# A change to a kernel

A Trainium2 kernel in Tile for eight cores. Each change is traced through the code before it is run; then its result is given, and at the end why.

## The inputs

From the reference program:

~~~python
D_MODEL = 2048
BATCH = 1
SEQ = 512
DEPTH = 1
CHUNK = 64
D_MIX = D_MODEL
D_LRU = D_MIX // 2
D_POOL = D_MIX - D_LRU
LRU_HEADS = 16
LRU_HEAD_DIM = D_LRU // LRU_HEADS
CONV_WIDTH = 4
LRU_C = 8.0
POOL_WINDOWS = (2, 4, 8, 16)
POOL_GROUPS = len(POOL_WINDOWS)
POOL_GROUP_DIM = D_POOL // POOL_GROUPS
D_FF = ((8 * D_MODEL + 3 * 256 - 1) // (3 * 256)) * 256
N_MOD = 6
EPS = 1e-6
kernel_name = "hybrid_rglru_pool_swiglu_adaln"
_drawn_inputs = setup_float32
def setup_float32(seed: int = 0) -> dict:
    key = jax.random.key(0)
    ks = jax.random.split(key, 24)
    f32 = jnp.float32
    nrm = lambda k, shape, s: jax.random.normal(k, shape, f32) * s
    a0 = jax.random.uniform(ks[12], (DEPTH, D_LRU), f32, 0.9, 0.999)
    s0 = a0 ** (1.0 / LRU_C)
    lam = jnp.log(s0) - jnp.log1p(-s0)
    return {
        "x": nrm(ks[0], (BATCH, SEQ, D_MODEL), 1.0),
        "c": nrm(ks[1], (BATCH, D_MODEL), 1.0),
        "w_ada": nrm(ks[2], (DEPTH, D_MODEL, N_MOD * D_MODEL), 0.5 * D_MODEL ** -0.5),
        "b_ada": nrm(ks[3], (DEPTH, N_MOD * D_MODEL), 0.02),
        "g_norm_mix": 1.0 + nrm(ks[4], (DEPTH, D_MODEL), 0.05),
        "w_in": nrm(ks[5], (DEPTH, D_MODEL, 2 * D_LRU + D_POOL), D_MODEL ** -0.5),
        "w_conv": nrm(ks[6], (DEPTH, CONV_WIDTH, D_LRU), CONV_WIDTH ** -0.5),
        "b_conv": nrm(ks[7], (DEPTH, D_LRU), 0.02),
        "w_rg_a": nrm(ks[8], (DEPTH, LRU_HEADS, LRU_HEAD_DIM, LRU_HEAD_DIM), LRU_HEAD_DIM ** -0.5),
        "b_rg_a": nrm(ks[9], (DEPTH, D_LRU), 0.02),
        "w_rg_i": nrm(ks[10], (DEPTH, LRU_HEADS, LRU_HEAD_DIM, LRU_HEAD_DIM), LRU_HEAD_DIM ** -0.5),
        "b_rg_i": nrm(ks[11], (DEPTH, D_LRU), 0.02),
        "lru_lambda": lam,
        "w_pool": nrm(ks[13], (DEPTH, POOL_GROUPS, POOL_GROUP_DIM, POOL_GROUP_DIM), POOL_GROUP_DIM ** -0.5),
        "ls_pool": 1.0 + nrm(ks[14], (DEPTH, POOL_GROUPS, POOL_GROUP_DIM), 0.1),
        "w_out": nrm(ks[15], (DEPTH, D_MIX, D_MODEL), D_MIX ** -0.5),
        "g_norm_ffn": 1.0 + nrm(ks[16], (DEPTH, D_MODEL), 0.05),
        "w_ffn_gate": nrm(ks[17], (DEPTH, D_MODEL, D_FF), D_MODEL ** -0.5),
        "w_ffn_up": nrm(ks[18], (DEPTH, D_MODEL, D_FF), D_MODEL ** -0.5),
        "w_ffn_down": nrm(ks[19], (DEPTH, D_FF, D_MODEL), D_FF ** -0.5),
        "g_norm_final": 1.0 + nrm(ks[20], (D_MODEL,), 0.05),
    }
def setup_float32(seed=0):
    import zlib
    import numpy as np
    out = dict(_drawn_inputs(seed))
    spreads = {}
    factors = {'g_norm_mix': 3.609,
     'b_conv': 4.122,
     'b_rg_a': 25.373,
     'b_rg_i': 8.0,
     'ls_pool': 2.951,
     'g_norm_ffn': 3.991}
    for name, (base, spread) in spreads.items():
        noise = np.random.default_rng([zlib.crc32(name.encode()), seed]).standard_normal(out[name].shape)
        drawn = base * np.exp(spread * noise) if base else spread * noise
        out[name] = __import__('jax').numpy.asarray(drawn.astype(out[name].dtype))
    for name, factor in factors.items():
        out[name] = (out[name] * factor).astype(out[name].dtype)
    return out
def setup_inputs():
    return {k: jnp.asarray(v).astype(jnp.bfloat16) for k, v in setup_float32(0).items()}
~~~

## The kernel

This version passes the check below.

~~~python
import ml_dtypes
import numpy as np
import concourse.bass as bass
from concourse import mybir
CORES = ("core_a", "core_b", "hbm")
F = mybir.ActivationFunctionType
A = mybir.AluOpType
BF = mybir.dt.bfloat16
F32 = mybir.dt.float32
EPS = 1e-6
def input_shard_spec():
    last = (None, CORES)
    return {
        "g_norm_mix": last,
        "g_norm_ffn": last,
        "w_conv": (None, None, CORES),
        "b_conv": last,
        "b_rg_a": last,
        "b_rg_i": last,
        "lru_lambda": last,
        "w_rg_a": (None, CORES, None, None),
        "w_rg_i": (None, CORES, None, None),
        "w_out": (None, None, CORES),
        "w_ffn_gate": (None, None, CORES),
        "w_ffn_up": (None, None, CORES),
        "w_ffn_down": (None, None, CORES),
        "g_norm_final": (CORES,),
    }
def pool_bands():
    out = np.zeros((8, 128, 272), np.float32)
    s = np.arange(128)[:, None]
    t = np.arange(128)[None, :]
    for r in range(8):
        w = 2 ** (r // 2 + 1)
        inside = (s <= t) & (s > t - w)
        out[r, :, 0:128] = inside / np.minimum(t + 1, w) - (s == t)
        out[r, :, 128:256] = inside / w - (s == t)
        t2 = np.arange(16)[None, :] + 128
        out[r, :, 256:272] = (s > t2 - w) / w
    return out.astype(ml_dtypes.bfloat16)
def kernel(tc, ins, outs):
    nc = tc.nc
    out = outs[0][0]
    T = 256
    K = 1024
    band_dram = nc.inline_tensor(pool_bands(), name="pool_bands")
    ident_dram = nc.inline_tensor(np.eye(128).astype(ml_dtypes.bfloat16), name="ident128")
    dve, act, pe, pool, sp = nc.vector, nc.scalar, nc.tensor, nc.gpsimd, nc.sync
    E = mybir.EngineType
    X = mybir.AxisListType.X
    with tc.sbuf_pool(name="keep", bufs=1) as keep, \
         tc.sbuf_pool(name="r1", bufs=1) as r1, \
         tc.sbuf_pool(name="r2", bufs=1) as r2p, \
         tc.sbuf_pool(name="r3", bufs=1) as r3, \
         tc.sbuf_pool(name="r4", bufs=1) as r4, \
         tc.psum_pool(name="ps", bufs=8) as psp, \
         tc.manual_schedule(engines={E.PE, E.Activation, E.DVE, E.Pool, E.SP}):
        def ps_tile(dtype=F32):
            return psp.tile([128, 512 if dtype == F32 else 1024], dtype, tag="ps", name="ps")
        def kt(shape, dtype, name, bufs=None):
            return keep.tile(shape, dtype, name=name, tag=name, bufs=bufs)
        place = {"xrb": 40 * K, "hst": 40 * K + 2112}
        at = 40 * K + 2112 + 2048
        for n, b in (("xc", 1024), ("gr", 1024), ("gl", 1024), ("tr", 1024), ("ti", 1024), ("a", 1024), ("tn", 1024), ("xcb", 512), ("x1", 1024), ("sq2", 512), ("x1b2", 512)):
            place[n] = at
            at += 2 * b
        place["xn"] = place["tr"]
        def et(shape, dtype, name, bufs=None):
            if name in place:
                return r2p.tile(shape, dtype, name=name, tag=name, bufs=bufs, offset=place[name])
            return kt(shape, dtype, name, bufs)
        st1g = kt([128, 8, 4], F32, "st1g")
        s2g = kt([128, 8, 2], F32, "s2g")
        hg = [r1.tile([128, 8, 2, T], BF, name=f"hg{c}", offset=8 * K * c) for c in range(2)]
        yg = [r2p.tile([128, 8, 2, T], BF, name=f"yg{c}", offset=8 * K * c) for c in range(2)]
        sg = [kt([128, 8, 2], F32, f"sg{c}") for c in range(2)]
        zg = [kt([128, 8, 2, T], BF, f"zg{c}") for c in range(2)]
        def meet(shared, n):
            return tc.collective(replica_groups=[list(range(8))], shared_outs=[t[:] for t in shared], sems=n)
        AG3 = "R p f -> S p R f"
        AG4 = "R p j f -> S p R j f"
        first = meet([st1g, s2g, *hg, *yg, *sg, *zg], 10)
        cc = first.__enter__()
        sems = list(cc.sems)
        def gather(dst, src, pat):
            s = sems.pop(0)
            cc.remote_dma_broadcast_einops(dst[:], src[:], remote_sem=s, repeat=pat)
            cc.wait_inc(s, 16, acquire=[dst[:]])
        DEPTH = 3
        queued = []
        sync_dep = mybir.DependencyInfo(mybir.DependencyClass.Sync, mybir.DependencyReason.DATA)
        def load(o, i):
            d = sp.dma_start(out=o, in_=i)
            if len(queued) >= DEPTH:
                tc.add_manual_dep(d.ins, queued[-DEPTH].ins.name, sync_dep, reason="queue depth")
            queued.append(d)
        wo = r4.tile([128, 16, 256], BF, name="wo", offset=0)
        wov = ins["w_out"][0].rearrange("(k p) m -> p k m", p=128)
        def load_wo(k):
            load(wo[:, k:k + 4, :], wov[:, k:k + 4, :])
        crow = kt([16, 128], BF, "crow")
        prow = kt([20, 128], BF, "prow")
        ident = kt([128, 128], BF, "ident")
        wpl = r3.tile([128, 8, 256], BF, name="wpl", offset=0)
        wplv = ins["w_pool"][0].rearrange("g (h c) d -> c (g h) d", c=128)
        act.dma_start(out=crow[:], in_=ins["c"][0].rearrange("(j p) -> j p", p=128))
        act.dma_start(out=ident[:], in_=ident_dram[:, :])
        act.dma_start(out=wpl[:, 0:4], in_=wplv[:, 0:4])
        pool.dma_start(out=prow[0:4, :], in_=ins["w_conv"][0])
        for i, n in enumerate(("b_conv", "b_rg_a", "b_rg_i", "lru_lambda")):
            (pool if i % 2 else act).dma_start(out=prow[4 + i:5 + i, :], in_=ins[n][:, :])
        act.dma_start(out=prow[8:10, :], in_=ins["g_norm_mix"][0].rearrange("(j p) -> j p", p=128))
        act.dma_start(out=prow[10:12, :], in_=ins["g_norm_ffn"][0].rearrange("(j p) -> j p", p=128))
        pool.dma_start(out=prow[12:20, :], in_=ins["ls_pool"][0].rearrange("g (j p) -> (g j) p", p=128))
        pid = sp.partition_id()
        xs = kt([128, 4, 256], BF, "xs")
        load(xs[:], ins["x"][0].rearrange("(t p) (r m) -> p t r m", p=128, r=8)[:, :, bass.ds(pid, 1), :].rearrange("p t r m -> p t (r m)"))
        badar = kt([6, 256], BF, "badar")
        bview = ins["b_ada"][0].rearrange("(t r m) -> t r m", t=6, r=8)
        sp.dma_start(out=badar[:], in_=bview[:, bass.ds(pid, 1), :].rearrange("t r m -> t (r m)"))
        aview = ins["w_ada"][0].rearrange("(k p) (t r m) -> p k t r m", p=128, t=6, r=8)
        def load_ada(t):
            if t == 5:
                w = kt([128, 16, 256], BF, "ada5")
            else:
                w = r2p.tile([128, 16, 256], BF, name="ada", tag="ada", bufs=3, offset=16 * K)
            for k in range(0, 16, 4):
                load(w[:, k:k + 4, :], aview[:, k:k + 4, t, bass.ds(pid, 1), :].rearrange("p k r m -> p k (r m)"))
            return w
        ada = {1: load_ada(1), 0: load_ada(0)}
        win = [r1.tile([128, 16, 128], BF, name=f"win{c}", offset=16 * K + 4 * K * c) for c in range(3)]
        wiv = ins["w_in"][0].rearrange("(k p) (c r m) -> p k c r m", p=128, c=3, r=8)
        def load_win(c):
            for k in range(0, 16, 4):
                load(win[c][:, k:k + 4, :], wiv[:, k:k + 4, c, bass.ds(pid, 1), :].rearrange("p k r m -> p k (r m)"))
        load_win(0)
        wra = kt([128, 128], BF, "wra")
        wri = kt([128, 128], BF, "wri")
        pool.memset(wra[:], 0.0)
        pool.memset(wri[:], 0.0)
        for h in range(2):
            q = slice(64 * h, 64 * h + 64)
            sp.dma_start(out=wra[q, q], in_=ins["w_rg_a"][0, h])
            sp.dma_start(out=wri[q, q], in_=ins["w_rg_i"][0, h])
        load_win(1)
        band = kt([128, 272], BF, "band")
        sp.dma_start(out=band[:], in_=band_dram[bass.ds(pid, 1), :, :].rearrange("r p t -> p (r t)"))
        load_win(2)
        load_wo(8)
        load_wo(12)
        load(wpl[:, 4:8], wplv[:, 4:8])
        ada[2] = load_ada(2)
        load_wo(0)
        load_wo(4)
        ada[4] = load_ada(4)
        ada[3] = load_ada(3)
        bgt2 = kt([1, 256], BF, "bgt2")
        sp.dma_start(out=bgt2[:], in_=bview[5:6, bass.ds(pid, 1), :].rearrange("t r m -> t (r m)"))
        gfr = kt([1, 256], BF, "gfr")
        sp.dma_start(out=gfr[:], in_=ins["g_norm_final"][:].rearrange("(o m) -> o m", o=1))
        guv = [ins[n][0].rearrange("(k p) f -> p k f", p=128) for n in ("w_ffn_gate", "w_ffn_up")]
        gu = []
        for k in range(0, 16, 2):
            g = r1.tile([128, 2, 1408], BF, name=f"gu{k}", offset=2816 * (14 - k))
            load(g[:, :, 0:704], guv[0][:, k:k + 2, :])
            load(g[:, :, 704:1408], guv[1][:, k:k + 2, :])
            gu += [g[:, 0, :], g[:, 1, :]]
        ada[5] = load_ada(5)
        dn = kt([128, 8, 5, 256], BF, "dn")
        dnh = kt([64, 8, 256], BF, "dnh")
        dv = ins["w_ffn_down"][0].rearrange("(r f) d -> r f d", r=8)
        load(dnh[:], dv[:, 640:704].rearrange("r p d -> p r d"))
        for r in range(8):
            load(dn[:, r], dv[r, 0:640].rearrange("(j p) d -> p j d", p=128))
        ones = kt([128, 128], BF, "ones")
        epst = kt([128, 1], F32, "epst")
        xrb = et([128, 515], F32, "xrb")
        dve.memset(epst[:], EPS)
        dve.memset(ones[:], 1.0)
        dve.memset(xrb[:, 0:3], 0.0)
        warm = kt([128, 1], F32, "warm")
        act.activation(warm[:], epst[:], F.Tanh)
        pt = ps_tile(BF)
        pe.transpose(pt[:, 0:16], crow[:, :], ident[0:16, 0:16])
        pcc = kt([128, 16], F32, "pcc")
        dve.tensor_copy(pcc[:], pt[:, 0:16])
        cth = kt([128, 16], F32, "c_th")
        cact = kt([128, 16], BF, "cact")
        act.activation(cth[:], pcc[:], F.Tanh, scale=0.5)
        dve.scalar_tensor_tensor(cth[:], cth[:], 1.0, pcc[:], op0=A.add, op1=A.mult)
        dve.tensor_scalar(cact[:], cth[:], 0.5, None, op0=A.mult)
        pt = ps_tile(BF)
        for j in range(2):
            pe.transpose(pt[:, 6 * j:6 * j + 6], badar[:, 128 * j:128 * j + 128], ident[0:6, 0:6])
        bada = kt([128, 2, 6], F32, "bada")
        dve.tensor_copy(bada[:].rearrange("p j t -> p (j t)"), pt[:, 0:12])
        pt = ps_tile(BF)
        pe.transpose(pt[:, 0:20], prow[:, :], ident[0:20, 0:20])
        pc = kt([128, 20], F32, "pc")
        dve.tensor_copy(pc[:], pt[:, 0:20])
        wcv = [pc[:, i:i + 1] for i in range(4)]
        bconv, lam = pc[:, 4:5], pc[:, 7:8]
        sm = kt([128, 16], F32, "sm")
        ab, e, w1, d, eq, ls, s4, n4, ha, hi = [sm[:, i:i + 1] for i in range(10)]
        dve.scalar_tensor_tensor(ab, lam, -1.0, lam, op0=A.mult, op1=A.min)
        ssq = kt([128, 4], F32, "ssq")
        junk = kt([128, 256], BF, "junk", bufs=2)
        act.activation(e, ab, F.Exp)
        act.activation(w1, e, F.Ln, bias=1.0)
        for t in range(4):
            dve.scalar_tensor_tensor(junk[:], xs[:, t, :], 1.0, xs[:, t, :], op0=A.mult, op1=A.mult, accum_out=ssq[:, t:t + 1])
        gather(st1g, ssq, AG3)
        xsT = kt([128, 2, 512], BF, "xsT")
        for j in range(2):
            p = ps_tile(BF)
            for t in range(4):
                pe.transpose(p[:, 128 * t:128 * t + 128], xs[:, t, 128 * j:128 * j + 128], ident[:])
            act.activation(xsT[:, j, :], p[:, 0:512], F.Copy)
        def rstd_rows(stat, n):
            r = kt([128, 4], F32, "rrow", bufs=3)
            dve.tensor_reduce(r[:, 0:n], stat[:].rearrange("p r t -> p t r"), axis=X, op=A.add)
            act.activation(r[:, 0:n], r[:, 0:n], F.Sqrt, scale=1.0 / 2048, bias=epst[:])
            dve.reciprocal(r[:, 0:n], r[:, 0:n])
            p = ps_tile()
            for i in range(n):
                g = kt([128, 128], BF, "diag", bufs=4)
                dve.tensor_scalar(g[:], ident[:], r[:, i:i + 1], None, op0=A.mult)
                pe.matmul(p[:, 128 * i:128 * i + 128], ones[:], g[:], start=True, stop=True)
            return p
        mod = kt([128, 2, 6], F32, "mod")
        gs1 = kt([128, 2], F32, "gs1")
        xn = et([128, 2, 512], F32, "xn")
        hb = [kt([128, 2, T], BF, f"hb{c}") for c in range(2)]
        def ada_cols(t):
            p = ps_tile()
            for k4 in range(0, 16, 4):
                for j in range(2):
                    for k in range(k4, k4 + 4):
                        pe.matmul(p[:, j:j + 1], ada[t][:, k, 128 * j:128 * j + 128], cact[:, k:k + 1], start=k == 0 and j == 0, stop=k == 15 and j == 1)
            dve.tensor_tensor(mod[:, :, t], p[:, 0:2], bada[:, :, t], op=A.add)
        def warm_pe(n):
            p = ps_tile()
            for i in range(n):
                pe.matmul(p[:, 0:256], ones[:], xsT[:, 0, 0:256], start=True, stop=True)
        def norm_in(c):
            for j in range(2):
                dve.tensor_tensor(xn[:, j, T * c:T * c + T], xsT[:, j, T * c:T * c + T], rows[:, T * c:T * c + T], op=A.mult)
        def modulate_in(c):
            for j in range(2):
                dve.tensor_scalar(hb[c][:, j, :], xn[:, j, T * c:T * c + T], gs1[:, j:j + 1], mod[:, j, 0:1], op0=A.mult, op1=A.add)
            gather(hg[c], hb[c], AG4)
        ada_cols(1)
        dve.scalar_tensor_tensor(gs1[:], mod[:, :, 1], 1.0, pc[:, 8:10], op0=A.add, op1=A.mult)
        dve.tensor_scalar(d, e, 1.0, -1.0, op0=A.add, op1=A.add)
        dve.tensor_scalar(eq, d, 0.0, None, op0=A.is_equal)
        dve.tensor_tensor(d, d, eq, op=A.add)
        dve.reciprocal(d, d)
        dve.tensor_tensor(w1, w1, d, op=A.mult)
        dve.tensor_tensor(w1, w1, eq, op=A.add)
        dve.tensor_tensor(w1, w1, e, op=A.mult)
        dve.tensor_scalar(ls, lam, 0.0, None, op0=A.min)
        dve.tensor_tensor(ls, ls, w1, op=A.subtract)
        dve.tensor_scalar(s4, ls, 4.0, None, op0=A.mult)
        dve.tensor_scalar(n4, ls, -4.0, None, op0=A.mult)
        dve.tensor_scalar(ha, pc[:, 5:6], 0.5, None, op0=A.mult)
        dve.tensor_scalar(hi, pc[:, 6:7], 0.5, None, op0=A.mult)
        rows = rstd_rows(st1g, 4)
        act.activation(warm[:], epst[:], F.Tanh)
        norm_in(0)
        ada_cols(0)
        modulate_in(0)
        norm_in(1)
        warm_pe(16)
        hst = et([128, 512], F32, "hst")
        xpt = kt([128, 4, 128], BF, "xpt")
        yt = [kt([128, 2, T], BF, f"yt{c}") for c in range(2)]
        def ft(n, dt=F32):
            return et([128, T], dt, n, bufs=2)
        def hk(c, k):
            return hg[c][:, k // 2, k % 2, :]
        def mix(c):
            lo = 3 + T * c
            pr, pg = ps_tile(), ps_tile()
            for k in range(16):
                pe.matmul(pr[:, 0:T], win[0][:, k, :], hk(c, k), start=k == 0, stop=k == 15)
            act.activation(xrb[:, lo:lo + T], pr[:, 0:T], F.Copy)
            xc, xcb = ft("xc"), ft("xcb", BF)
            act.activation(xc[:], pr[:, 0:T], F.Identity, scale=wcv[3], bias=bconv)
            for i in (2, 1, 0):
                dve.scalar_tensor_tensor(xc[:], xrb[:, lo - 3 + i:lo - 3 + i + T], wcv[i], xc[:], op0=A.mult, op1=A.add)
            dve.tensor_copy(xcb[:], xc[:])
            if c == 0:
                modulate_in(1)
            for k in range(16):
                pe.matmul(pg[:, 0:T], win[1][:, k, :], hk(c, k), start=k == 0, stop=k == 15)
            q = ps_tile()
            pe.matmul(q[:, 0:T], wra[:], xcb[:], start=True, stop=True)
            pe.matmul(q[:, T:2 * T], wri[:], xcb[:], start=True, stop=True)
            tr, ti, a, tn, gr, gl = [ft(n) for n in ("tr", "ti", "a", "tn", "gr", "gl")]
            act.activation(gr[:], pg[:, 0:T], F.Copy)
            act.activation(gl[:], gr[:], F.Square)
            pool.tensor_scalar(gl[:], gl[:], 0.044715 * 0.7978845608028654, 0.7978845608028654, op0=A.mult, op1=A.add)
            pool.tensor_tensor(gl[:], gl[:], gr[:], op=A.mult)
            act.activation(tr[:], q[:, 0:T], F.Tanh, scale=0.5, bias=ha)
            act.activation(a[:], tr[:], F.Exp, scale=s4, bias=s4)
            act.activation(tn[:], tr[:], F.Tanh, scale=n4, bias=n4)
            act.activation(ti[:], q[:, T:2 * T], F.Tanh, scale=0.5, bias=hi)
            act.activation(gl[:], gl[:], F.Tanh)
            dve.tensor_tensor(tr[:], a[:], a[:], op=A.mult)
            dve.scalar_tensor_tensor(tn[:], tr[:], 1.0, tn[:], op0=A.add, op1=A.mult)
            dve.scalar_tensor_tensor(ti[:], ti[:], 1.0, xc[:], op0=A.add, op1=A.mult)
            act.activation(tn[:], tn[:], F.Sqrt, scale=0.25)
            if c:
                fold_pool()
            for t in (2 * c, 2 * c + 1):
                p = ps_tile()
                for k in range(16):
                    pe.matmul(p[:, 0:128], hk(c, k)[:, 128 * (t % 2):128 * (t % 2) + 128], win[2][:, k, :], start=k == 0, stop=k == 15)
                act.activation(xpt[:, t, :], p[:, 0:128], F.Copy)
            dve.scalar_tensor_tensor(gl[:], gl[:], 1.0, gr[:], op0=A.add, op1=A.mult)
            dve.tensor_tensor(ti[:], ti[:], tn[:], op=A.mult)
            init = 0.0 if c == 0 else hst[:, T - 1:T]
            dve.tensor_tensor_scan(hst[:, T * c:T * c + T], a[:], ti[:], init, A.mult, A.add)
            dve.scalar_tensor_tensor(yt[c][:, 0, :], hst[:, T * c:T * c + T], 0.5, gl[:], op0=A.mult, op1=A.mult)
            p = ps_tile()
            for t in (2 * c, 2 * c + 1):
                b0 = 0 if t == 0 else 128
                o = 128 * (t % 2)
                pe.matmul(p[:, o:o + 128], xpt[:, t, :], band[:, b0:b0 + 128], start=True, stop=t == 0)
                if t:
                    pe.matmul(p[:, o:o + 16], xpt[:, t - 1, :], band[:, 256:272], start=False, stop=True)
            dve.tensor_copy(yt[c][:, 1, :], p[:, 0:T])
            gather(yg[c], yt[c], AG4)
            if c == 0:
                act.activation(warm[:], epst[:], F.Tanh)
        wpT = r3.tile([128, 4, 2, 256], BF, name="wpT", offset=4 * K)
        w2 = kt([128, 8, 256], BF, "w2")
        def fold_pool():
            for g in range(4):
                p = ps_tile(BF)
                for dt in range(2):
                    for h in range(2):
                        pe.transpose(p[:, 256 * dt + 128 * h:256 * dt + 128 * h + 128], wpl[:, 2 * g + h, 128 * dt:128 * dt + 128], ident[:])
                for dt in range(2):
                    dve.tensor_scalar(wpT[:, g, dt, :], p[:, 256 * dt:256 * dt + 256], pc[:, 12 + 2 * g + dt:13 + 2 * g + dt], None, op0=A.mult)
            for g in range(4):
                p = ps_tile()
                for h in range(2):
                    for dt in range(2):
                        pe.matmul(p[:, 256 * h:256 * h + 256], wpT[:, g, dt, 128 * h:128 * h + 128], wo[:, 8 + 2 * g + dt, :], start=dt == 0, stop=dt == 1)
                act.activation(w2[:, 2 * g:2 * g + 2, :].rearrange("p h m -> p (h m)"), p[:, 0:512], F.Copy)
        mix(0)
        mix(1)
        x1k = kt([128, 4, 256], BF, "x1k")
        gs2 = kt([128, 2], F32, "gs2")
        sh2 = kt([128, 2], F32, "sh2")
        def out_matmuls(c):
            p = ps_tile()
            for half, w in ((1, w2), (0, wo)):
                for j in range(2):
                    for r in range(8):
                        pe.matmul(p[:, T * j:T * j + T], w[:, r, 128 * j:128 * j + 128], yg[c][:, r, half, :], start=half == 1 and j == 0 and r == 0, stop=half == 0 and j == 1 and r == 7)
            return p
        def out_stats(c, p):
            x1 = []
            st = kt([128, 2], F32, f"st{c}")
            s = et([128, 2, T], BF, "sq2", bufs=1)
            for j in range(2):
                x = et([128, T], F32, "x1", bufs=2)
                dve.scalar_tensor_tensor(x[:], p[:, T * j:T * j + T], mod[:, j, 2:3], xsT[:, j, T * c:T * c + T], op0=A.mult, op1=A.add)
                act.activation(s[:, j, :], x[:], F.Square)
                x1.append(x)
            p = ps_tile()
            for i in range(2):
                for j in range(2):
                    pe.matmul(p[:, i:i + 1], s[:, j, 128 * i:128 * i + 128], ones[:, 0:1], start=j == 0, stop=j == 1)
            dve.tensor_copy(st[:], p[:, 0:2])
            gather(sg[c], st, AG3)
            return x1
        def out_gather(c, x1):
            z = kt([128, 2, T], BF, f"z{c}")
            for j in range(2):
                dve.tensor_scalar(z[:, j, :], x1[j][:], gs2[:, j:j + 1], None, op0=A.mult)
            gather(zg[c], z, AG4)
        def out_tokens(c, x1):
            b = et([128, 2, T], BF, "x1b2", bufs=1)
            for j in range(2):
                act.activation(b[:, j, :], x1[j][:], F.Copy)
            p = ps_tile(BF)
            for i in range(2):
                for j in range(2):
                    pe.transpose(p[:, 256 * i + 128 * j:256 * i + 128 * j + 128], b[:, j, 128 * i:128 * i + 128], ident[:])
            act.activation(x1k[:, 2 * c:2 * c + 2, :].rearrange("p t m -> p (t m)"), p[:, 0:512], F.Copy)
        cb = r3.tile([128, 16, 128], BF, name="cb", offset=0)
        for k in range(16):
            pool.tensor_scalar(cb[:, k, :], ones[:], cact[:, k:k + 1], None, op0=A.mult)
        ada_cols(2)
        po = out_matmuls(0)
        ada_cols(4)
        dve.scalar_tensor_tensor(gs2[:], mod[:, :, 4], 1.0, pc[:, 10:12], op0=A.add, op1=A.mult)
        x1 = out_stats(0, po)
        out_gather(0, x1)
        out_tokens(0, x1)
        ada_cols(3)
        dve.tensor_copy(sh2[:], mod[:, :, 3])
        gather(s2g, sh2, AG3)
        po = out_matmuls(1)
        x1 = out_stats(1, po)
        out_gather(1, x1)
        out_tokens(1, x1)
        warm_pe(16)
        def norm_rows(c):
            p = rstd_rows(sg[c], 2)
            rb = kt([128, T], BF, f"rb{c}")
            act.activation(rb[:], p[:, 0:T], F.Copy)
            return rb
        def norm_tile(c, k, rb):
            h = zg[c][:, k // 2, k % 2, :]
            dve.tensor_tensor(h, h, rb[:], op=A.mult)
            dve.tensor_scalar(h, h, s2g[:, k // 2, k % 2:k % 2 + 1], None, op0=A.add)
        def gu_w(k, m):
            return gu[k][:, 128 * m:128 * m + 128]
        def zk(c, k):
            return zg[c][:, k // 2, k % 2, :]
        rb = norm_rows(0)
        acc = [ps_tile() for _ in range(6)]
        def acc_half(m):
            return acc[m][:, 0:T] if m < 6 else acc[m - 6][:, T:2 * T]
        for k in range(16):
            norm_tile(0, k, rb)
            for m in (5, 0, 6, 1, 7, 2, 8, 3, 9, 4, 10):
                pe.matmul(acc_half(m), gu_w(k, m), zk(0, k), start=k == 0 and m < 6, stop=k == 15 and m >= 5)
        first.__exit__(None, None, None)
        rb1 = norm_rows(1)
        for k in range(16):
            norm_tile(1, k, rb1)
        act.activation(warm[:], epst[:], F.Silu)
        gt2 = kt([128, 256], F32, "gt2")
        gfb = kt([128, 256], F32, "gfb")
        def gt2_rows():
            p = ps_tile()
            for k in range(16):
                pe.matmul(p[:, 0:256], cb[:, k, :], ada[5][:, k, :], start=k == 0, stop=False)
            pe.matmul(p[:, 0:256], ones[0:1, :], bgt2[:], start=False, stop=True)
            pe.matmul(p[:, 256:512], ones[0:1, :], gfr[:], start=True, stop=True)
            dve.tensor_copy(gt2[:], p[:, 0:256])
            dve.tensor_copy(gfb[:], p[:, 256:512])
        fh, fg = [], []
        for c, o in ((0, 16 * K), (1, 0)):
            fh.append(r2p.tile([64, 8, T], BF, name=f"fh{c}", offset=o))
            fg.append([r2p.tile([128, 8, T], BF, name=f"fg{c}_{j}", offset=(o + 4 * K * (j + 1)) if c == 0 or j < 3 else 4 * K * (10 + j - 3)) for j in range(5)])
        og = [r2p.tile([128, 8, 256], BF, name=f"og{t}", offset=48 * K + 4 * K * t) for t in range(4)]
        osg = [kt([128, 8, 1], F32, f"osg{t}") for t in range(4)]
        second = meet([*fg[0], *fg[1], *fh, *og, *osg], 20)
        cc = second.__enter__()
        sems = list(cc.sems)
        def gate_silu(pgate, n=128):
            g = keep.tile([n, T], BF, name="fsil", tag=f"fsil{n}", bufs=3 if n == 128 else 1)
            act.activation(g[:], pgate, F.Silu)
            return g
        def multiply(c, j, g, lo, hi):
            n = 64 if j == 5 else 128
            f = keep.tile([n, T], BF, name="fo", tag="fo", bufs=3)
            dve.tensor_tensor(f[0:64, :], g[0:64, :], lo[64:128, :], op=A.mult)
            if j < 5:
                dve.tensor_tensor(f[64:128, :], g[64:128, :], hi[0:64, :], op=A.mult)
            gather(fh[c] if j == 5 else fg[c][j], f, AG3)
        g5 = gate_silu(acc[5][0:64, 0:T], 64)
        for j in range(5):
            g = gate_silu(acc[j][:, 0:T])
            multiply(0, j, g, acc[5][:, 0:T] if j == 0 else acc[j - 1][:, T:2 * T], acc[j][:, T:2 * T])
        multiply(0, 5, g5, acc[4][:, T:2 * T], None)
        prev = None
        for j in (5, 0, 1, 2, 3, 4):
            p = ps_tile()
            for h, m in ((0, 5),) if j == 5 else ((0, j), (1, 6 + j)):
                for k in range(16):
                    pe.matmul(p[:, T * h:T * h + T], gu_w(k, m), zk(1, k), start=k == 0, stop=k == 15)
            if j == 5:
                g5 = gate_silu(p[0:64, 0:T], 64)
                prev = p[:, 0:T]
            else:
                g = gate_silu(p[:, 0:T])
                multiply(1, j, g, prev, p[:, T:2 * T])
                prev = p[:, T:2 * T]
            if j == 2:
                gt2_rows()
        multiply(1, 5, g5, prev, None)
        act.activation(warm[:], epst[:], F.Sqrt)
        def down(t):
            c, i = t // 2, t % 2
            ts = slice(128 * i, 128 * i + 128)
            p = ps_tile()
            n = 0
            for j in (0, 1, 2, 3, 4, 5):
                for r in range(8):
                    lhs = fh[c][:, r, ts] if j == 5 else fg[c][j][:, r, ts]
                    rhs = dnh[:, r, :] if j == 5 else dn[:, r, j, :]
                    pe.matmul(p[:, 0:256], lhs, rhs, start=n == 0, stop=n == 47)
                    n += 1
            x2 = kt([128, 256], F32, "x2", bufs=2)
            dve.tensor_tensor(x2[:], p[:, 0:256], gt2[:], op=A.mult)
            dve.tensor_tensor(x2[:], x2[:], x1k[:, t, :], op=A.add)
            s = kt([128, 1], F32, f"fs{t}")
            act.activation(junk[:], x2[:], F.Square, accum_out=s[:])
            o = kt([128, 256], BF, "ot", bufs=2)
            dve.tensor_tensor(o[:], x2[:], gfb[:], op=A.mult)
            gather(osg[t], s, AG3)
            gather(og[t], o, AG3)
        def final(t):
            r = kt([128, 1], F32, f"fr{t}")
            dve.tensor_reduce(r[:], osg[t][:].rearrange("p r o -> p (o r)"), axis=X, op=A.add)
            act.activation(r[:], r[:], F.Sqrt, scale=1.0 / 2048, bias=epst[:])
            dve.reciprocal(r[:], r[:])
            o = r4.tile([128, 2048], BF, name="ofin", tag="ofin", bufs=2, offset=0)
            src = og[t][:].rearrange("p r m -> p (r m)")
            dve.tensor_scalar(o[:, 0:1280], src[:, 0:1280], r[:], None, op0=A.mult)
            act.activation(o[:, 1280:2048], src[:, 1280:2048], F.Copy, scale=r[:])
            sp.dma_start(out=out[128 * t:128 * t + 128, :], in_=o[:])
        for t in range(4):
            down(t)
            if t:
                final(t - 1)
        final(3)
        second.__exit__(None, None, None)
~~~

## The check

Each version is built for the chip and then run in the instruction-level simulator with its race detector on. The run must end, and the outputs must be finite and agree with the reference within bounds. A version can fail by a data race, a semaphore race, a deadlock, NaN or inf, wrong values, a read of memory that it has not written, or a refusal by the build. The simulator fills memory that was never written with NaN and refuses most reads of bytes that still belong to an earlier tile. Tile gives a tile its slot at its first write; tiles of one tag take their slots in the order in which the code first writes them, while other ready work may be reordered; a deadlock over slots is found when the kernel is built.

## Change 1, to the kernel above

~~~diff
--- before.py
+++ after.py
@@ -61,10 +61,10 @@
             return keep.tile(shape, dtype, name=name, tag=name, bufs=bufs)
         place = {"xrb": 40 * K, "hst": 40 * K + 2112}
         at = 40 * K + 2112 + 2048
-        for n, b in (("xc", 1024), ("gr", 1024), ("gl", 1024), ("tr", 1024), ("ti", 1024), ("a", 1024), ("tn", 1024), ("xcb", 512), ("x1", 1024), ("sq2", 512), ("x1b2", 512)):
+        for n, b in (("xc", 1024), ("gr", 1024), ("gl", 1024), ("tr", 1024), ("ti", 1024), ("a", 1024), ("tn", 1024), ("xcb", 512), ("sq2", 512), ("x1b2", 512)):
             place[n] = at
             at += 2 * b
-        place["xn"] = place["tr"]
+        place["x1"] = place["xc"]
         def et(shape, dtype, name, bufs=None):
             if name in place:
                 return r2p.tile(shape, dtype, name=name, tag=name, bufs=bufs, offset=place[name])
@@ -86,14 +86,18 @@
             s = sems.pop(0)
             cc.remote_dma_broadcast_einops(dst[:], src[:], remote_sem=s, repeat=pat)
             cc.wait_inc(s, 16, acquire=[dst[:]])
-        DEPTH = 3
+        QUEUE = 2.6
         queued = []
         sync_dep = mybir.DependencyInfo(mybir.DependencyClass.Sync, mybir.DependencyReason.DATA)
-        def load(o, i):
+        def load(o, i, us=0.76):
             d = sp.dma_start(out=o, in_=i)
-            if len(queued) >= DEPTH:
-                tc.add_manual_dep(d.ins, queued[-DEPTH].ins.name, sync_dep, reason="queue depth")
-            queued.append(d)
+            ahead = 0.0
+            for q, t in reversed(queued):
+                if ahead >= QUEUE:
+                    tc.add_manual_dep(d.ins, q.ins.name, sync_dep, reason="queue depth")
+                    break
+                ahead += t
+            queued.append((d, us))
         wo = r4.tile([128, 16, 256], BF, name="wo", offset=0)
         wov = ins["w_out"][0].rearrange("(k p) m -> p k m", p=128)
         def load_wo(k):
@@ -105,13 +109,24 @@
         wplv = ins["w_pool"][0].rearrange("g (h c) d -> c (g h) d", c=128)
         act.dma_start(out=crow[:], in_=ins["c"][0].rearrange("(j p) -> j p", p=128))
         act.dma_start(out=ident[:], in_=ident_dram[:, :])
-        act.dma_start(out=wpl[:, 0:4], in_=wplv[:, 0:4])
+        epst = kt([128, 1], F32, "epst")
+        warm = kt([128, 1], F32, "warm")
+        dve.memset(epst[:], EPS)
+        act.activation(warm[:], epst[:], F.Tanh)
         pool.dma_start(out=prow[0:4, :], in_=ins["w_conv"][0])
         for i, n in enumerate(("b_conv", "b_rg_a", "b_rg_i", "lru_lambda")):
             (pool if i % 2 else act).dma_start(out=prow[4 + i:5 + i, :], in_=ins[n][:, :])
         act.dma_start(out=prow[8:10, :], in_=ins["g_norm_mix"][0].rearrange("(j p) -> j p", p=128))
         act.dma_start(out=prow[10:12, :], in_=ins["g_norm_ffn"][0].rearrange("(j p) -> j p", p=128))
         pool.dma_start(out=prow[12:20, :], in_=ins["ls_pool"][0].rearrange("g (j p) -> (g j) p", p=128))
+        wra = kt([128, 128], BF, "wra")
+        wri = kt([128, 128], BF, "wri")
+        pool.memset(wra[:], 0.0)
+        pool.memset(wri[:], 0.0)
+        for h in range(2):
+            q = slice(64 * h, 64 * h + 64)
+            pool.dma_start(out=wra[q, q], in_=ins["w_rg_a"][0, h])
+            pool.dma_start(out=wri[q, q], in_=ins["w_rg_i"][0, h])
         pid = sp.partition_id()
         xs = kt([128, 4, 256], BF, "xs")
         load(xs[:], ins["x"][0].rearrange("(t p) (r m) -> p t r m", p=128, r=8)[:, :, bass.ds(pid, 1), :].rearrange("p t r m -> p t (r m)"))
@@ -134,52 +149,40 @@
             for k in range(0, 16, 4):
                 load(win[c][:, k:k + 4, :], wiv[:, k:k + 4, c, bass.ds(pid, 1), :].rearrange("p k r m -> p k (r m)"))
         load_win(0)
-        wra = kt([128, 128], BF, "wra")
-        wri = kt([128, 128], BF, "wri")
-        pool.memset(wra[:], 0.0)
-        pool.memset(wri[:], 0.0)
-        for h in range(2):
-            q = slice(64 * h, 64 * h + 64)
-            sp.dma_start(out=wra[q, q], in_=ins["w_rg_a"][0, h])
-            sp.dma_start(out=wri[q, q], in_=ins["w_rg_i"][0, h])
+        load(wpl[:, 0:4], wplv[:, 0:4])
+        load(wpl[:, 4:8], wplv[:, 4:8])
         load_win(1)
         band = kt([128, 272], BF, "band")
         sp.dma_start(out=band[:], in_=band_dram[bass.ds(pid, 1), :, :].rearrange("r p t -> p (r t)"))
         load_win(2)
         load_wo(8)
         load_wo(12)
-        load(wpl[:, 4:8], wplv[:, 4:8])
         ada[2] = load_ada(2)
         load_wo(0)
         load_wo(4)
         ada[4] = load_ada(4)
         ada[3] = load_ada(3)
-        bgt2 = kt([1, 256], BF, "bgt2")
-        sp.dma_start(out=bgt2[:], in_=bview[5:6, bass.ds(pid, 1), :].rearrange("t r m -> t (r m)"))
         gfr = kt([1, 256], BF, "gfr")
         sp.dma_start(out=gfr[:], in_=ins["g_norm_final"][:].rearrange("(o m) -> o m", o=1))
         guv = [ins[n][0].rearrange("(k p) f -> p k f", p=128) for n in ("w_ffn_gate", "w_ffn_up")]
         gu = []
         for k in range(0, 16, 2):
             g = r1.tile([128, 2, 1408], BF, name=f"gu{k}", offset=2816 * (14 - k))
-            load(g[:, :, 0:704], guv[0][:, k:k + 2, :])
-            load(g[:, :, 704:1408], guv[1][:, k:k + 2, :])
+            load(g[:, :, 0:704], guv[0][:, k:k + 2, :], 1.06)
+            load(g[:, :, 704:1408], guv[1][:, k:k + 2, :], 1.06)
             gu += [g[:, 0, :], g[:, 1, :]]
         ada[5] = load_ada(5)
         dn = kt([128, 8, 5, 256], BF, "dn")
-        dnh = kt([64, 8, 256], BF, "dnh")
+        dnh = kt([128, 4, 256], BF, "dnh")
         dv = ins["w_ffn_down"][0].rearrange("(r f) d -> r f d", r=8)
-        load(dnh[:], dv[:, 640:704].rearrange("r p d -> p r d"))
+        for h in range(2):
+            load(dnh[64 * h:64 * h + 64], dv[h::2, 640:704].rearrange("r p d -> p r d"), 0.4)
         for r in range(8):
             load(dn[:, r], dv[r, 0:640].rearrange("(j p) d -> p j d", p=128))
         ones = kt([128, 128], BF, "ones")
-        epst = kt([128, 1], F32, "epst")
         xrb = et([128, 515], F32, "xrb")
-        dve.memset(epst[:], EPS)
         dve.memset(ones[:], 1.0)
         dve.memset(xrb[:, 0:3], 0.0)
-        warm = kt([128, 1], F32, "warm")
-        act.activation(warm[:], epst[:], F.Tanh)
         pt = ps_tile(BF)
         pe.transpose(pt[:, 0:16], crow[:, :], ident[0:16, 0:16])
         pcc = kt([128, 16], F32, "pcc")
@@ -189,6 +192,17 @@
         act.activation(cth[:], pcc[:], F.Tanh, scale=0.5)
         dve.scalar_tensor_tensor(cth[:], cth[:], 1.0, pcc[:], op0=A.add, op1=A.mult)
         dve.tensor_scalar(cact[:], cth[:], 0.5, None, op0=A.mult)
+        ssq = kt([128, 4], F32, "ssq")
+        junk = kt([128, 256], BF, "junk", bufs=2)
+        for t in range(4):
+            dve.scalar_tensor_tensor(junk[:], xs[:, t, :], 1.0, xs[:, t, :], op0=A.mult, op1=A.mult, accum_out=ssq[:, t:t + 1])
+        gather(st1g, ssq, AG3)
+        xsT = kt([128, 2, 512], BF, "xsT")
+        for j in range(2):
+            p = ps_tile(BF)
+            for t in range(4):
+                pe.transpose(p[:, 128 * t:128 * t + 128], xs[:, t, 128 * j:128 * j + 128], ident[:])
+            act.activation(xsT[:, j, :], p[:, 0:512], F.Copy)
         pt = ps_tile(BF)
         for j in range(2):
             pe.transpose(pt[:, 6 * j:6 * j + 6], badar[:, 128 * j:128 * j + 128], ident[0:6, 0:6])
@@ -203,19 +217,7 @@
         sm = kt([128, 16], F32, "sm")
         ab, e, w1, d, eq, ls, s4, n4, ha, hi = [sm[:, i:i + 1] for i in range(10)]
         dve.scalar_tensor_tensor(ab, lam, -1.0, lam, op0=A.mult, op1=A.min)
-        ssq = kt([128, 4], F32, "ssq")
-        junk = kt([128, 256], BF, "junk", bufs=2)
         act.activation(e, ab, F.Exp)
-        act.activation(w1, e, F.Ln, bias=1.0)
-        for t in range(4):
-            dve.scalar_tensor_tensor(junk[:], xs[:, t, :], 1.0, xs[:, t, :], op0=A.mult, op1=A.mult, accum_out=ssq[:, t:t + 1])
-        gather(st1g, ssq, AG3)
-        xsT = kt([128, 2, 512], BF, "xsT")
-        for j in range(2):
-            p = ps_tile(BF)
-            for t in range(4):
-                pe.transpose(p[:, 128 * t:128 * t + 128], xs[:, t, 128 * j:128 * j + 128], ident[:])
-            act.activation(xsT[:, j, :], p[:, 0:512], F.Copy)
         def rstd_rows(stat, n):
             r = kt([128, 4], F32, "rrow", bufs=3)
             dve.tensor_reduce(r[:, 0:n], stat[:].rearrange("p r t -> p t r"), axis=X, op=A.add)
@@ -229,7 +231,7 @@
             return p
         mod = kt([128, 2, 6], F32, "mod")
         gs1 = kt([128, 2], F32, "gs1")
-        xn = et([128, 2, 512], F32, "xn")
+        xn = kt([128, 2, 512], F32, "xn")
         hb = [kt([128, 2, T], BF, f"hb{c}") for c in range(2)]
         def ada_cols(t):
             p = ps_tile()
@@ -251,6 +253,13 @@
             gather(hg[c], hb[c], AG4)
         ada_cols(1)
         dve.scalar_tensor_tensor(gs1[:], mod[:, :, 1], 1.0, pc[:, 8:10], op0=A.add, op1=A.mult)
+        rows = rstd_rows(st1g, 4)
+        act.activation(w1, e, F.Ln, bias=1.0)
+        act.activation(warm[:], epst[:], F.Tanh)
+        norm_in(0)
+        ada_cols(0)
+        modulate_in(0)
+        norm_in(1)
         dve.tensor_scalar(d, e, 1.0, -1.0, op0=A.add, op1=A.add)
         dve.tensor_scalar(eq, d, 0.0, None, op0=A.is_equal)
         dve.tensor_tensor(d, d, eq, op=A.add)
@@ -264,12 +273,6 @@
         dve.tensor_scalar(n4, ls, -4.0, None, op0=A.mult)
         dve.tensor_scalar(ha, pc[:, 5:6], 0.5, None, op0=A.mult)
         dve.tensor_scalar(hi, pc[:, 6:7], 0.5, None, op0=A.mult)
-        rows = rstd_rows(st1g, 4)
-        act.activation(warm[:], epst[:], F.Tanh)
-        norm_in(0)
-        ada_cols(0)
-        modulate_in(0)
-        norm_in(1)
         warm_pe(16)
         hst = et([128, 512], F32, "hst")
         xpt = kt([128, 4, 128], BF, "xpt")
@@ -290,7 +293,7 @@
                 dve.scalar_tensor_tensor(xc[:], xrb[:, lo - 3 + i:lo - 3 + i + T], wcv[i], xc[:], op0=A.mult, op1=A.add)
             dve.tensor_copy(xcb[:], xc[:])
             if c == 0:
-                modulate_in(1)
+                fold_scale()
             for k in range(16):
                 pe.matmul(pg[:, 0:T], win[1][:, k, :], hk(c, k), start=k == 0, stop=k == 15)
             q = ps_tile()
@@ -309,9 +312,9 @@
             dve.tensor_tensor(tr[:], a[:], a[:], op=A.mult)
             dve.scalar_tensor_tensor(tn[:], tr[:], 1.0, tn[:], op0=A.add, op1=A.mult)
             dve.scalar_tensor_tensor(ti[:], ti[:], 1.0, xc[:], op0=A.add, op1=A.mult)
+            if c == 0:
+                modulate_in(1)
             act.activation(tn[:], tn[:], F.Sqrt, scale=0.25)
-            if c:
-                fold_pool()
             for t in (2 * c, 2 * c + 1):
                 p = ps_tile()
                 for k in range(16):
@@ -333,9 +336,10 @@
             gather(yg[c], yt[c], AG4)
             if c == 0:
                 act.activation(warm[:], epst[:], F.Tanh)
+                fold_pool()
         wpT = r3.tile([128, 4, 2, 256], BF, name="wpT", offset=4 * K)
         w2 = kt([128, 8, 256], BF, "w2")
-        def fold_pool():
+        def fold_scale():
             for g in range(4):
                 p = ps_tile(BF)
                 for dt in range(2):
@@ -343,6 +347,7 @@
                         pe.transpose(p[:, 256 * dt + 128 * h:256 * dt + 128 * h + 128], wpl[:, 2 * g + h, 128 * dt:128 * dt + 128], ident[:])
                 for dt in range(2):
                     dve.tensor_scalar(wpT[:, g, dt, :], p[:, 256 * dt:256 * dt + 256], pc[:, 12 + 2 * g + dt:13 + 2 * g + dt], None, op0=A.mult)
+        def fold_pool():
             for g in range(4):
                 p = ps_tile()
                 for h in range(2):
@@ -354,19 +359,19 @@
         x1k = kt([128, 4, 256], BF, "x1k")
         gs2 = kt([128, 2], F32, "gs2")
         sh2 = kt([128, 2], F32, "sh2")
-        def out_matmuls(c):
-            p = ps_tile()
-            for half, w in ((1, w2), (0, wo)):
-                for j in range(2):
+        def out_matmuls(c, cols, p=None):
+            p = p or ps_tile()
+            for j in cols:
+                for half, w in ((1, w2), (0, wo)):
                     for r in range(8):
-                        pe.matmul(p[:, T * j:T * j + T], w[:, r, 128 * j:128 * j + 128], yg[c][:, r, half, :], start=half == 1 and j == 0 and r == 0, stop=half == 0 and j == 1 and r == 7)
+                        pe.matmul(p[:, T * j:T * j + T], w[:, r, 128 * j:128 * j + 128], yg[c][:, r, half, :], start=half == 1 and r == 0, stop=half == 0 and r == 7)
             return p
         def out_stats(c, p):
             x1 = []
             st = kt([128, 2], F32, f"st{c}")
             s = et([128, 2, T], BF, "sq2", bufs=1)
             for j in range(2):
-                x = et([128, T], F32, "x1", bufs=2)
+                x = et([128, T], F32, "x1", bufs=4)
                 dve.scalar_tensor_tensor(x[:], p[:, T * j:T * j + T], mod[:, j, 2:3], xsT[:, j, T * c:T * c + T], op0=A.mult, op1=A.add)
                 act.activation(s[:, j, :], x[:], F.Square)
                 x1.append(x)
@@ -391,24 +396,6 @@
                 for j in range(2):
                     pe.transpose(p[:, 256 * i + 128 * j:256 * i + 128 * j + 128], b[:, j, 128 * i:128 * i + 128], ident[:])
             act.activation(x1k[:, 2 * c:2 * c + 2, :].rearrange("p t m -> p (t m)"), p[:, 0:512], F.Copy)
-        cb = r3.tile([128, 16, 128], BF, name="cb", offset=0)
-        for k in range(16):
-            pool.tensor_scalar(cb[:, k, :], ones[:], cact[:, k:k + 1], None, op0=A.mult)
-        ada_cols(2)
-        po = out_matmuls(0)
-        ada_cols(4)
-        dve.scalar_tensor_tensor(gs2[:], mod[:, :, 4], 1.0, pc[:, 10:12], op0=A.add, op1=A.mult)
-        x1 = out_stats(0, po)
-        out_gather(0, x1)
-        out_tokens(0, x1)
-        ada_cols(3)
-        dve.tensor_copy(sh2[:], mod[:, :, 3])
-        gather(s2g, sh2, AG3)
-        po = out_matmuls(1)
-        x1 = out_stats(1, po)
-        out_gather(1, x1)
-        out_tokens(1, x1)
-        warm_pe(16)
         def norm_rows(c):
             p = rstd_rows(sg[c], 2)
             rb = kt([128, T], BF, f"rb{c}")
@@ -422,36 +409,62 @@
             return gu[k][:, 128 * m:128 * m + 128]
         def zk(c, k):
             return zg[c][:, k // 2, k % 2, :]
+        ada_cols(2)
+        po = out_matmuls(0, (0, 1))
+        ada_cols(4)
+        dve.scalar_tensor_tensor(gs2[:], mod[:, :, 4], 1.0, pc[:, 10:12], op0=A.add, op1=A.mult)
+        xa = out_stats(0, po)
+        out_gather(0, xa)
+        ada_cols(3)
+        dve.tensor_copy(sh2[:], mod[:, :, 3])
+        gather(s2g, sh2, AG3)
+        po = out_matmuls(1, (0,))
         rb = norm_rows(0)
+        out_matmuls(1, (1,), po)
+        for k in range(4):
+            norm_tile(0, k, rb)
+        xb = out_stats(1, po)
+        out_gather(1, xb)
+        for k in range(4, 16):
+            norm_tile(0, k, rb)
+        warm_pe(12)
         acc = [ps_tile() for _ in range(6)]
         def acc_half(m):
             return acc[m][:, 0:T] if m < 6 else acc[m - 6][:, T:2 * T]
         for k in range(16):
-            norm_tile(0, k, rb)
             for m in (5, 0, 6, 1, 7, 2, 8, 3, 9, 4, 10):
                 pe.matmul(acc_half(m), gu_w(k, m), zk(0, k), start=k == 0 and m < 6, stop=k == 15 and m >= 5)
+            if k == 2:
+                out_tokens(0, xa)
+            if k == 3:
+                out_tokens(1, xb)
+            if k == 9:
+                rb1 = norm_rows(1)
+                for kk in range(16):
+                    norm_tile(1, kk, rb1)
         first.__exit__(None, None, None)
-        rb1 = norm_rows(1)
-        for k in range(16):
-            norm_tile(1, k, rb1)
         act.activation(warm[:], epst[:], F.Silu)
         gt2 = kt([128, 256], F32, "gt2")
         gfb = kt([128, 256], F32, "gfb")
         def gt2_rows():
-            p = ps_tile()
-            for k in range(16):
-                pe.matmul(p[:, 0:256], cb[:, k, :], ada[5][:, k, :], start=k == 0, stop=False)
-            pe.matmul(p[:, 0:256], ones[0:1, :], bgt2[:], start=False, stop=True)
+            ada_cols(5)
+            p = ps_tile()
+            for j in range(2):
+                dh, dl = [kt([128, 128], BF, "diag", bufs=4) for _ in range(2)]
+                dve.tensor_scalar(dh[:], ident[:], mod[:, j, 5:6], None, op0=A.mult)
+                dve.scalar_tensor_tensor(dl[:], ident[:], mod[:, j, 5:6], dh[:], op0=A.mult, op1=A.subtract)
+                pe.matmul(p[:, 128 * j:128 * j + 128], ones[:], dh[:], start=True, stop=False)
+                pe.matmul(p[:, 128 * j:128 * j + 128], ones[:], dl[:], start=False, stop=True)
             pe.matmul(p[:, 256:512], ones[0:1, :], gfr[:], start=True, stop=True)
             dve.tensor_copy(gt2[:], p[:, 0:256])
             dve.tensor_copy(gfb[:], p[:, 256:512])
         fh, fg = [], []
         for c, o in ((0, 16 * K), (1, 0)):
-            fh.append(r2p.tile([64, 8, T], BF, name=f"fh{c}", offset=o))
+            fh.append(r2p.tile([128, 8, T], BF, name=f"fh{c}", offset=o))
             fg.append([r2p.tile([128, 8, T], BF, name=f"fg{c}_{j}", offset=(o + 4 * K * (j + 1)) if c == 0 or j < 3 else 4 * K * (10 + j - 3)) for j in range(5)])
         og = [r2p.tile([128, 8, 256], BF, name=f"og{t}", offset=48 * K + 4 * K * t) for t in range(4)]
         osg = [kt([128, 8, 1], F32, f"osg{t}") for t in range(4)]
-        second = meet([*fg[0], *fg[1], *fh, *og, *osg], 20)
+        second = meet([*fg[0], *fg[1], fh[0][0:64], fh[1][0:64], *og, *osg], 20)
         cc = second.__enter__()
         sems = list(cc.sems)
         def gate_silu(pgate, n=128):
@@ -464,7 +477,9 @@
             dve.tensor_tensor(f[0:64, :], g[0:64, :], lo[64:128, :], op=A.mult)
             if j < 5:
                 dve.tensor_tensor(f[64:128, :], g[64:128, :], hi[0:64, :], op=A.mult)
-            gather(fh[c] if j == 5 else fg[c][j], f, AG3)
+            gather(fh[c][0:64] if j == 5 else fg[c][j], f, AG3)
+        def pair_halves(c):
+            dve.tensor_copy(fh[c][64:128, 0:8:2, :], fh[c][0:64, 1:8:2, :])
         g5 = gate_silu(acc[5][0:64, 0:T], 64)
         for j in range(5):
             g = gate_silu(acc[j][:, 0:T])
@@ -485,6 +500,7 @@
                 prev = p[:, T:2 * T]
             if j == 2:
                 gt2_rows()
+                pair_halves(0)
         multiply(1, 5, g5, prev, None)
         act.activation(warm[:], epst[:], F.Sqrt)
         def down(t):
@@ -492,12 +508,14 @@
             ts = slice(128 * i, 128 * i + 128)
             p = ps_tile()
             n = 0
-            for j in (0, 1, 2, 3, 4, 5):
+            for j in range(5):
                 for r in range(8):
-                    lhs = fh[c][:, r, ts] if j == 5 else fg[c][j][:, r, ts]
-                    rhs = dnh[:, r, :] if j == 5 else dn[:, r, j, :]
-                    pe.matmul(p[:, 0:256], lhs, rhs, start=n == 0, stop=n == 47)
+                    pe.matmul(p[:, 0:256], fg[c][j][:, r, ts], dn[:, r, j, :], start=n == 0, stop=False)
                     n += 1
+            for r in range(4):
+                pe.matmul(p[:, 0:256], fh[c][:, 2 * r, ts], dnh[:, r, :], start=False, stop=r == 3)
+            if t:
+                final(t - 1)
             x2 = kt([128, 256], F32, "x2", bufs=2)
             dve.tensor_tensor(x2[:], p[:, 0:256], gt2[:], op=A.mult)
             dve.tensor_tensor(x2[:], x2[:], x1k[:, t, :], op=A.add)
@@ -507,6 +525,8 @@
             dve.tensor_tensor(o[:], x2[:], gfb[:], op=A.mult)
             gather(osg[t], s, AG3)
             gather(og[t], o, AG3)
+            if t == 0:
+                pair_halves(1)
         def final(t):
             r = kt([128, 1], F32, f"fr{t}")
             dve.tensor_reduce(r[:], osg[t][:].rearrange("p r o -> p (o r)"), axis=X, op=A.add)
@@ -519,7 +539,5 @@
             sp.dma_start(out=out[128 * t:128 * t + 128, :], in_=o[:])
         for t in range(4):
             down(t)
-            if t:
-                final(t - 1)
         final(3)
         second.__exit__(None, None, None)
~~~

### Trace

1. Hunks in order.
   - `place`: `x1` leaves the chain and aliases `xc`; `xn` leaves `tr`.
   - `load`: queue depth measured in microseconds.
   - `epst`, `warm`, `wra`, `wri` and their DMAs move; both `wpl` halves go to SP; `bgt2` goes; `dnh` becomes [128,4,256].
   - The `ssq`/`xsT` block moves earlier, `Ln` moves later, `xn` becomes a `keep` tile, and the `ls` chain follows `norm_in(1)`.
   - In `mix(0)`: `fold_scale`, a later `modulate_in(1)`, then `fold_pool`.
   - `out_matmuls` takes columns; `x1` has bufs=4; `cb` goes.
   - The feed-forward order changes: tokens and `norm_rows(1)` run inside the `acc` loop.
   - `gt2_rows` uses `ada_cols(5)` and diagonals.
   - `fh` has 128 partitions, with `fh[c][0:64]` shared; `pair_halves` is new; `final(t-1)` moves inside `down(t)`.

2. Placement. `xc` starts at 40960+2112+2048 = 45120, then `gr` 47168, `gl` 49216, `tr` 51264, `ti` 53312, `a` 55360, `tn` 57408, `xcb` 59456, `sq2` 60480, `x1b2` 61504 to 62528. `x1` takes 4 x 1024 from 45120, ending at 49216. That is exactly `xc` plus `gr`. Their last readers are in `mix(1)`, before `out_stats(0)`. `sq2` and `x1b2` need 1024 bytes each and have them. The alias closes.

3. Does `xn` need to leave `tr`? `modulate_in(1)` now follows the writes of `tr` and `ti`, so an alias would lose the data. `xn = kt(...)` gives it its own bytes.

4. SBUF space.
   - r1 ends at gu0: 39424+5632 = 45056. r2 ends at og3: 65536. r3 8192, r4 8192. Sum 126976.
   - `keep`: shared stats and `zg` 16704; crow, prow, ident 768; epst, warm 64; wra, wri 512; xs 2048; badar 512; ada5 8192; band 544; gfr 512; dn 20480; dnh 2048; ones 256. Running 52640.
   - pcc, cth, cact 160; bada, pc, sm 224; ssq 32; junk 1024; xsT 2048; rrow 96; diag 1024; mod, gs1 96; xn 4096; hb 2048. Running 63488.
   - xpt 1024; yt 2048; w2 4096; x1k 2048; gs2, sh2 64; st 64; z 2048; rb 1024; gt2, gfb 2048; osg 128. Running 78080.
   - fsil 2048; fo 1536; x2 2048; fs 128; ot 1024; fr 128. Sum 84992.
   - Total 211968 against 224 KiB less 16 KiB, about 208 KiB, the figure in the Trainium skill's SBUF page. It fits by about 850 bytes. Growth is +4096-2048-512 = +1536.

5. `load`. With 0.76 entries, `ahead` goes 0, 0.76, 1.52, 2.28, 3.04, so the dependency goes to the fifth previous load. All edges point backwards on SP, and tuples are unpacked as `q, t`. No cycle arises.
   Does an SP load wait on something that needs a later load? `ada[4]` needs the slot of `ada[1]`, read by `ada_cols(1)`; `ada[3]` needs that of `ada[0]`. `gu` needs `win` and `hg` free, hence `mix(1)`. `mix` needs `wpl`, the `win` tiles and `wo[8:16]`, all queued earlier. Closed.

6. Early blocks. `epst` is memset before the `Tanh`. `wra` and `wri` are memset by Pool, then written by Pool DMAs, with Tile tracking the overlap. `e` is written before the late `Ln`; `w1` is first read in the chain after it. `ha`, `hi`, `s4`, `n4` are written before `mix(0)`. `pc` is written before `gs1` and `fold_scale`.

7. `fold_scale` and `fold_pool` are defined before `mix(0)` is called. `wpT` at 4K is clear of `wpl` at 0..4K. `fold_pool` reads `wo[:, 8 + 2*g + dt]`, rows 8 to 15, loaded before `ada[2]`. `w2` is complete before `out_matmuls(0)`. `pg` is first written after the four fold tiles, and these are freed by DVE; no bank is held in a cycle.

8. `out_matmuls`. For j=0: `w2` r=0 starts, `wo` r=7 stops. For j=1, `start` at r=0 clears written-bits for the whole bank. Does that damage columns 0:256? The PSUM page says bits are cleared, not data, and that group has ended. For c=1, `norm_rows(0)` runs between the halves in another bank. `p = p or ps_tile()` receives the existing tile. Closed.

9. Order in the feed-forward part. `norm_rows(0)` on DVE waits for `sg[0]`; each peer sends that in `out_stats(0)`, earlier in its own program. `norm_tile(0, k)` needs `zg[0]` and `s2g`, both sent before. At k=9, `norm_rows(1)` needs `sg[1]`, sent by `out_stats(1)`, also earlier. No cross-core circle.
   `xa` and `xb` hold four `x1` slots, matching bufs=4. The one `x1b2` slot is freed by the first transposes. Both token calls precede `first.__exit__`, and the later tiles over that memory come after.

10. PSUM banks. Six `acc` banks stay live through the loop. `out_tokens(0)`, `out_tokens(1)` and `norm_rows(1)` each add one. Would a strict rotation give the ninth tile the bank of a live `acc`? Slots come from a free pool, so two banks serve the three: the token tiles free after an ACT copy that waits for no later PE work. The `acc` bits are per bank, so transposes elsewhere do not clear them. Closed on the free-pool behaviour.

11. `gt2_rows`. `ada_cols(5)` writes `mod[:, :, 5]` from `ada[5]` and bias row 5 of `badar`. `dh` is the rounded diagonal and `dl` the remainder; `ones` sums each column, so column 128j+i gets `mod[i, j, 5]` almost exactly. Each pair is start then accumulate, completed before the next `start`; `gfr` uses 256:512. `diag` has four slots for four tiles. `cb` and `bgt2` have no remaining reader.

12. `dnh` and `fh`. `dv[h::2, 640:704]` puts ranks 0,2,4,6 on partitions 0:64 and 1,3,5,7 on 64:128. `pair_halves` copies slots 1,3,5,7 to slots 0,2,4,6 of the upper half. `fh[c][:, 2 * r, ts]` therefore holds ranks 2r and 2r+1, against `dnh[:, r]` with the same two. Contraction rows match, and no unwritten upper slot is read: only even slots are used.
    Operand legality: one SBUF input starting at 0, output at 64, both on quadrant boundaries; having one input it is not the two-SBUF-input hazard of the VectorE page. The `dl` operation has `ident`, `dh` and its scalar all starting at partition 0.

13. Order around `pair_halves`. The `fh[0]` gather is issued in `multiply(0, 5, ...)`, with `wait_inc(s, 16, acquire=[dst[:]])` on `fh[0][0:64]`; the copy reads inside that range. Peers write only 0:64, the copy writes only 64:128, so they do not race. `fh[1]` is paired after `down(0)` and first used in `down(2)`. The upper half covers old `ada` or `yg` bytes, whose readers come before the tile takes its place.

14. Semaphores. First meeting: st1g, hg0, hg1, yg0, yg1, sg0, zg0, s2g, sg1, zg1 = 10. Second: 10 for `fg`, 2 for `fh`, 8 for `osg` and `og` = 20. Every core pops alike. `final(t-1)` runs for t=1,2,3 and then `final(3)`: each once, needing gathers sent in `down(t-1)`. The name is bound before the loop.

15. Weighing. No fault was found. The thinnest points are the roughly 850 spare bytes and the partial shared output. The riskiest new access is the read of `fh[c][0:64, 1:8:2]` in `pair_halves`, closed by `wait_inc(..., acquire=[dst[:]])` on that same range. Whether the builder takes a partition slice in `shared_outs` is not printed. The forecast is a pass.

Verdict before the run: it passes the check (chance of passing: 83 in 100).

### Result

The version passed the check.

## Why change 1 passed

A near version deadlocked:

~~~text
concourse.bass_interp.DeadlockException: Deadlock detected!
Tile xn_299 (needed by I-356, InstTensorTensor from kernel.py::249) is waiting for a slot of tag 'offset=39424 bytes=4096 bufs=1 align_bytes=32' of pool 'r1' (bufs=1); live tiles on the bytes of that tag's free slots: gu0_210.
Tile gu4_216 (needed by I-217, InstDMACopy from kernel.py::93) is waiting for a slot of tag 'offset=28160 bytes=5632 bufs=1 align_bytes=32' of pool 'r1' (bufs=1); live tiles on the bytes of that tag's free slots: win2_172.
If tiles on the same bytes must be live at the same time, give one of them other bytes, for example with offset= or a larger ring window.
[cut]
~~~

From that version to this one:

~~~diff
--- before.py
+++ after.py
@@ -232,5 +232,5 @@
         mod = kt([128, 2, 6], F32, "mod")
         gs1 = kt([128, 2], F32, "gs1")
-        xn = r1.tile([128, 2, 512], F32, name="xn", offset=39424)
+        xn = kt([128, 2, 512], F32, "xn")
         hb = [kt([128, 2, T], BF, f"hb{c}") for c in range(2)]
         def ada_cols(t):
~~~

The place most easily broken is the memory of `xn`, which must live from `norm_in(0)` until `modulate_in(1)` in `mix(0)`. `xn = kt([128, 2, 512], F32, "xn")` gives it `keep` bytes that no other tile uses.

The near version put it at byte 39424 of `r1`. `gu0` has offset 2816 * 14 = 39424 and 5632 bytes, so it covers all 4096 bytes of `xn`. `win` ends at 28672 and `hg` at 16384, so `gu0` waits for neither, and its load is written before `norm_in`. The message shows `gu0_210` live while `xn_299` waits.

`gu0` is released only after its feed-forward matmuls, in both token halves. Their `zg` operand descends from `hb`, and so from `xn`: a circle. The second line follows from it: `gu4`, at 28160, shares 512 bytes with `win2` (24576 to 28672), whose readers in `mix` need `hg`, and so `xn`.

The deciding rule comes from the stated slot behaviour and the message: a tile takes its slot at its first write, and a later tile on those bytes waits for its release. The run pins this pair. The near version yields no program, so nothing of it reaches a chip.

The trace in hindsight. Step 3 decided it with "gives it its own bytes", but for a partly wrong reason. Its "an alias would lose the data" is false: two tiles on the same bytes make the later one wait. With the old `tr` alias, `tr` would wait for `modulate_in(1)`, which now stands behind DVE work that reads `tr`; likely a deadlock, not run.

Step 5 is false in "`gu` needs `win` and `hg` free": `gu0` at 39424 and `gu2` at 33792 lie above the end of `win`, 28672, and can load early. That fact sinks the near version.

Step 10 leans on free-pool slots, and step 15 left the partition slice in `shared_outs` open; the pass settles both for the build. The sum in step 4, 211968 bytes, recounts correctly.

To carry over. When a tile is moved onto bytes shared through `offset=`, check which prefetch loads already hold those bytes without waiting, and whether their release depends on the moved tile.
